# A change to a kernel

A Trainium2 kernel in Tile. Each change is traced through the code before it is run; then its result is given, and at the end why.

## The inputs

From the reference program:

~~~python
D_MODEL = 1024
BATCH = 1
SEQ = 256
DEPTH = 1
MIX_WIDTH = D_MODEL
SGU_GROUPS = 4
SGU_CH = D_MODEL // 8
SGU_WIDTH = SGU_GROUPS * SGU_CH
CHUNK = 128
DIFF_HEADS = 4
DIFF_QK_DIM = D_MODEL // 16
DIFF_V_DIM = 2 * DIFF_QK_DIM
DIFF_QK_WIDTH = DIFF_HEADS * 2 * DIFF_QK_DIM
DIFF_WIDTH = DIFF_HEADS * DIFF_V_DIM
Q_BLOCK = 128
IN_WIDTH = 2 * SGU_WIDTH + 2 * DIFF_QK_WIDTH + DIFF_WIDTH
MEM_LEN = 256
MEM_HEADS = 4
MEM_HEAD_DIM = D_MODEL // MEM_HEADS
MEM_WIDTH = MEM_HEADS * MEM_HEAD_DIM
N_GROUPS = 4
EXPERTS_PER_GROUP = 8
N_EXPERTS = N_GROUPS * EXPERTS_PER_GROUP
TOP_K = 2
D_EXPERT = D_MODEL // 2
EXPERT_BLOCK = 128
RMS_EPS = 1e-6
LN_EPS = 1e-5
DEPTH_2 = 2
N_A_LAYERS = (DEPTH_2 + 1) // 2
N_B_LAYERS = DEPTH_2 - N_A_LAYERS
HEAD_DIM = 64
MEM_WIDTH_2 = MEM_HEADS * HEAD_DIM
PRIMARY_WIDTH = D_MODEL - MEM_WIDTH_2
B_HEADS = PRIMARY_WIDTH // HEAD_DIM
CONV_CH = PRIMARY_WIDTH
CONV_WIDTH = 31
D_FF = 256 * ((8 * D_MODEL // 3 + 255) // 256)
MOBA_BLOCK = 256
def setup_inputs(seed=0):
    out = dict(first_inputs(seed))
    for name, value in second_inputs(seed + 1).items():
        if name != "x":
            out[name + "_2"] = value
    return out
def setup_inputs(seed=0):
    import zlib
    import numpy as np
    out = dict(_drawn_inputs(seed))
    spreads = {}
    factors = {'sgu_ln_b': 4.055,
     'lambda_k1': 4.47,
     'lambda_q2': 4.519,
     'norm_xq': 2.751,
     'norm_mem': 3.775,
     'b_router_group': 18.62,
     'b_router_expert': 7.278,
     'ffn1_norm_g_2': 8.0,
     'mix_norm_g_2': 8.0,
     'mem_norm_g_2': 8.0,
     'mem_q_norm_g_2': 8.0,
     'mem_k_norm_g_2': 8.0,
     'ffn2_norm_g_2': 8.0,
     'a_dw_bias_2': 33.752,
     'a_ln_g_2': 64.0,
     'a_ln_b_2': 64.0,
     'kv_norm_g_2': 36.081,
     'k_norm_g_2': 33.023,
     'b_q_norm_g_2': 40.185}
    for name, (base, spread) in spreads.items():
        noise = np.random.default_rng([zlib.crc32(name.encode()), seed]).standard_normal(out[name].shape)
        drawn = base * np.exp(spread * noise) if base else spread * noise
        out[name] = __import__('jax').numpy.asarray(drawn.astype(out[name].dtype))
    for name, factor in factors.items():
        out[name] = (out[name] * factor).astype(out[name].dtype)
    return out
~~~

## The kernel

This version passes the check below. Parts that the changes do not touch are left out, as marked.

~~~python
import math
from contextlib import ExitStack
import concourse.bass as bass
import concourse.tile as tile
from concourse import mybir
from concourse._compat import with_exitstack
from concourse.masks import make_identity
F32 = mybir.dt.float32
F32R = mybir.dt.float32r
I32 = mybir.dt.int32
AF = mybir.ActivationFunctionType
ALU = mybir.AluOpType
AX = mybir.AxisListType
PSUM = bass.MemoryType.PSUM
P = 128
D = 1024
S = 256
NEG = -1.0e30
PIECES = 4
HALF = "half"
_MAGIC = 1.5 * 2.0**23
_FREQ = [1.0 / 500000.0 ** (i / 8.0) for i in range(8)]
def _parts(x, n, bits):
    out = []
    for _ in range(n):
        m, e = math.frexp(x)
        v = math.ldexp(round(math.ldexp(m, bits)), e - bits)
        out.append(v)
        x -= v
    return out
_TURN = _parts(1.0 / (2.0 * math.pi), 4, 11)
_ROWS = [
# ... lines 33 to 37 left out
class K:
    def __init__(self, ctx, tc, a, out):
        self.tc, self.nc, self.a, self.out = tc, tc.nc, a, out
        nc = self.nc
        E = ctx.enter_context
        self.const = E(tc.tile_pool(name="const", bufs=1))
        self.small = E(tc.tile_pool(name="small", bufs=4))
        self.xs = E(tc.tile_pool(name="xs", bufs=4))
        self.rings = [(E(tc.tile_pool(name="ring", bufs=3)), 3)]
        self.ps = E(tc.tile_pool(name="ps", bufs=4, space=PSUM))
        self.ring2 = E(ExitStack())
        self.sp = None
        self.n = self.turn = 0
        self.ident = self.const.tile([P, P], F32, name="ident")
        make_identity(nc, self.ident)
        self.ones = self.const.tile([P, P], F32, name="ones")
        nc.gpsimd.memset(self.ones, 1.0)
        self.mhalf = self.const.tile([P, 16], F32, name="mhalf")
        nc.gpsimd.memset(self.mhalf, -0.5)
        self.X = self.const.tile([P, 2, D], F32, name="X")
    def name(self, s):
        self.n += 1
        return f"{s}_{self.n}"
    def mm(self, out, l, r, start, stop):
        self.nc.tensor.matmul(out, l, r, start=start, stop=stop, skip_group_check=True)
    def bank(self, tag="mm"):
        return self.ps.tile([P, 512], F32, tag=tag, name=self.name(tag), bufs=4)
    def rsqrt(self, out, in_, scale, eps, w):
        nc = self.nc
        t = self.small.tile([P, 16], F32, tag="rsq", name=self.name("rsq"))
        nc.vector.tensor_scalar(t[: in_.shape[0], :w], in_, scale, eps, op0=ALU.mult, op1=ALU.add)
        nc.gpsimd.tensor_tensor(out=out, in0=t[: in_.shape[0], :w], in1=self.mhalf[: in_.shape[0], :w], op=ALU.pow)
    def first_rows(self):
        nc, a = self.nc, self.a
        g0 = self.const.tile([16, P], F32, name="g0")
        for i, nm in enumerate(("norm_mix", "norm_mem")):
            nc.sync.dma_start(g0[8 * i : 8 * i + 8, :], a[nm].rearrange("a (r p) -> (a r) p", p=P))
        self.G0 = self.const.tile([P, 16], F32, name="G0")
        t = self.bank()
        nc.tensor.transpose(t[:, :16], g0, self.ident[:16, :16])
        nc.vector.tensor_copy(self.G0, t[:, :16])
    def rows_to_partitions(self):
        nc, a = self.nc, self.a
        g1 = self.const.tile([P, P], F32, name="g1")
        g2 = self.const.tile([32, P], F32, name="g2")
        nc.gpsimd.memset(g1, 0.0)
        nc.gpsimd.memset(g2, 0.0)
        for tile_, rows in ((g1, _ROWS), (g2, _ROWS2)):
            for nm, r, n in rows:
                src = a[nm]
                if len(src.shape) == 2:
                    src = src.rearrange("a d -> (a d)")
                nc.scalar.dma_start(tile_[r : r + n, :], src.rearrange("(r p) -> r p", p=P))
        rows = [a[nm][l : l + 1, :] for l in range(2) for nm in ("mem_q_norm_g_2", "mem_k_norm_g_2")]
        rows += [a["k_norm_g_2"].rearrange("(o d) -> o d", o=1), a["b_q_norm_g_2"]]
        for i, r in enumerate(rows):
            for h in range(2):
                nc.scalar.dma_start(g2[18 + i : 19 + i, h * 64 : h * 64 + 64], r)
        self.G = self.const.tile([P, P], F32, name="G")
        self.G2 = self.const.tile([P, 32], F32, name="G2")
# ... lines 98 to 101 left out
        nc.vector.tensor_copy(self.G2, t[:, P : P + 32])
        self.grow = {nm: r for nm, r, _ in _ROWS}
    def load(self, src, pieces=1):
        n = src.shape[1]
        v = self.raw().rearrange("p (a b) -> p a b", a=n)
        for i in range(pieces):
            c = slice(i * n // pieces, (i + 1) * n // pieces)
            self.nc.sync.dma_start(v[:, c], src[:, c])
        return v
    def raw(self):
        order = [r for r, n in self.rings for _ in range(n)]
        self.turn += 1
        return order[self.turn % len(order)].tile([P, 2048], F32, tag="raw", name=self.name("raw"))
    def split(self, v):
        nc = self.nc
        k, n = v.shape[1], v.shape[2]
        hi = self.sp.tile([P, 2048], F32R, tag="hi", name=self.name("hi"))
        lo = self.sp.tile([P, 2048], F32R, tag="lo", name=self.name("lo"))
        v = v.rearrange("p a b -> p (a b)")
        for i in range(PIECES):
            c = slice(i * 2048 // PIECES, (i + 1) * 2048 // PIECES)
            nc.scalar.activation(hi[:, c], v[:, c], AF.Copy)
            nc.vector.tensor_tensor(out=lo[:, c], in0=v[:, c], in1=hi.bitcast(F32)[:, c], op=ALU.subtract)
        return hi.rearrange("p (a b) -> p a b", a=k), lo.rearrange("p (a b) -> p a b", a=k)
    def wcols(self, w, c0, n=256, pieces=1):
        self.wcols_last = self.split(self.load(w[:, c0 : c0 + n].rearrange("(k p) n -> p k n", p=P), pieces))
        return self.wcols_last
    def wrows(self, w, r0, c0=0, n=1024):
        kk = 2048 // n
        return self.split(self.load(w[r0 : r0 + kk * P, c0 : c0 + n].rearrange("(k p) n -> p k n", p=P)))
    def xpair(self):
        return tuple(self.xs.tile([P, 8, S], F32R, tag="x", name=self.name("x")) for _ in range(2))
    def hilo(self, hi, lo, src, scale=None):
        nc = self.nc
        if scale is None:
            h = nc.scalar.activation(hi, src, AF.Copy)
            l = nc.vector.tensor_tensor(out=lo, in0=src, in1=hi.bitcast(F32), op=ALU.subtract)
        else:
            h = nc.scalar.activation(hi, src, AF.Copy, scale=scale)
            l = nc.vector.scalar_tensor_tensor(out=lo, in0=src, scalar=scale, in1=hi.bitcast(F32), op0=ALU.mult, op1=ALU.subtract)
        return h.ins, l.ins
    def xT(self, X, outs, part=range(4)):
        nc = self.nc
        for k2 in part:
            b = self.bank()
            for kk in range(2):
                for t in range(2):
                    k = 2 * k2 + kk
                    nc.tensor.transpose(b[:, kk * S + t * P : kk * S + (t + 1) * P], X[:, t, k * P : (k + 1) * P], self.ident)
            for kk in range(2):
                k = 2 * k2 + kk
                for (h, l), g in outs:
                    self.behind = self.hilo(h[:, k, :], l[:, k, :], b[:, kk * S : (kk + 1) * S], g[:, k : k + 1])
    def gain(self, nm, l=0):
        r = self.grow[nm] + 8 * l
        return self.G[:, r : r + 8]
    def stats(self, X, behind=None):
        nc = self.nc
        if behind is not None:
            with self.tc.issue_after(behind[0]):
                return self.stats(X)
        ss = self.small.tile([P, 2], F32, tag="ss", name=self.name("ss"))
        rs = self.small.tile([P, 2], F32, tag="rs", name=self.name("rs"))
        for t in range(2):
            junk = self.small.tile([P, D], F32, tag="junk", name=self.name("junk"), bufs=1)
            nc.scalar.activation(junk, X[:, t, :], AF.Square, accum_out=ss[:, t : t + 1])
        self.rsqrt(rs, ss, 1.0 / D, 1e-6, 2)
        return rs
    def tokens_to_rows(self, rs):
        nc = self.nc
        b = self.bank()
        for t in range(2):
            dg = self.small.tile([P, P], F32, tag="diag", name=self.name("diag"), bufs=2)
            nc.vector.tensor_scalar(dg, self.ident, rs[:, t : t + 1], None, op0=ALU.mult)
            self.mm(b[:, t * P : (t + 1) * P], self.ones, dg, True, True)
        o = self.small.tile([P, S], F32, tag="rsb", name=self.name("rsb"), bufs=2)
        nc.scalar.activation(o, b[:, :S], AF.Copy)
        return o
    def proj_T(self, bank, w, x, js=(0, 1), k_outer=False, more=None):
        (wh, wl), (xh, xl) = w, x
        ks = range(8)
        order = [(k, j) for k in ks for j in js] if k_outer else [(k, j) for j in js for k in ks]
        for n, (k, j) in enumerate(order):
            if n == 4 and more is not None:
                more()
            o = bank[:, j * S : (j + 1) * S]
            c = slice(j * P, (j + 1) * P)
            self.mm(o, wh[:, k, c], xh[:, k, :], k == 0 and (j == 0 or not k_outer), False)
            self.mm(o, wh[:, k, c], xl[:, k, :], False, False)
            self.mm(o, wl[:, k, c], xh[:, k, :], False, k == 7)
    def wtok(self, w, c0):
        return [self.wrows(w, 512 * kk, c0, 512) for kk in range(2)]
    def tok512(self, w, c0, x, tag="mm", pre=None, more=None):
        banks = [[self.bank(tag)] for _ in range(2)]
        for kk in range(2):
            if kk and more is not None:
                more()
            self.proj_tok(banks, pre[kk] if pre else self.wrows(w, 512 * kk, c0, 512), x, 4 * kk, 4, kk == 0, kk == 1)
        return [b[0] for b in banks]
    def proj_tok(self, banks, w, x, k0, nk, first, last, width=512, halves=None, ts=(0, 1)):
        (wh, wl), (xh, xl) = w, x
        for hf in range(len(banks[0])) if halves is None else halves:
            c = slice(hf * width, (hf + 1) * width)
            for t in ts:
                ts_ = slice(t * P, (t + 1) * P)
                o = banks[t][hf][:, :width]
                for k in range(nk):
                    self.mm(o, xh[:, k0 + k, ts_], wh[:, k, c], first and k == 0, False)
                    self.mm(o, xh[:, k0 + k, ts_], wl[:, k, c], False, False)
                    self.mm(o, xl[:, k0 + k, ts_], wh[:, k, c], False, last and k == nk - 1)
    def add_ring(self, name, n, side=None):
        pool = self.ring2.enter_context(self.tc.tile_pool(name=name, bufs=n, side=side, reuse_waits="tile"))
        self.rings.append((pool, n))
    def out_proj(self, w, x, order=(0, 1, 2, 3), ahead=None):
        nc = self.nc
        banks = [[self.bank("acc") for _ in range(2)] for _ in range(2)]
# ... lines 218 to 222 left out
        if ahead is not None:
            ahead()
        def add(hf):
            for t in range(2):
                o = self.X[:, t, hf * 512 : (hf + 1) * 512]
                nc.vector.tensor_tensor(out=o, in0=banks[t][hf], in1=o, op=ALU.add)
        yield from self.last(banks, wt, x, 2 * order[3], 2, add)
    def last(self, banks, w, x, k0, nk, add):
        self.proj_tok(banks, w, x, k0, nk, False, True, halves=(0,))
        add(0)
        self.proj_tok(banks, w, x, k0, nk, False, True, halves=(1,), ts=(0,))
        yield HALF
        self.proj_tok(banks, w, x, k0, nk, False, True, halves=(1,), ts=(1,))
        add(1)
    def turn_over(self, gen, outs):
        for v in gen:
            if v is HALF:
                self.xT(self.X, outs, range(2))
        return lambda: self.xT(self.X, outs, range(2, 4))
def softmax_rows(k, src, n, scale, pool, tag, sum_out=None):
    nc = k.nc
    mx = k.small.tile([P, 4], F32, tag="smx", name=k.name("smx"))
    nc.vector.tensor_reduce(out=mx[:, 0:1], in_=src, axis=AX.X, op=ALU.max)
    if isinstance(scale, float):
        nc.vector.tensor_scalar(mx[:, 1:2], mx[:, 0:1], -scale, None, op0=ALU.mult)
    else:
        nc.vector.tensor_scalar(mx[:, 1:2], mx[:, 0:1], scale, -1.0, op0=ALU.mult, op1=ALU.mult)
    e = pool.tile([P, S], F32, tag=tag, name=k.name(tag))
    nc.scalar.activation(e[:, :n], src, AF.Exp, bias=mx[:, 1:2], scale=scale, accum_out=mx[:, 2:3])
    nc.vector.reciprocal(mx[:, 3:4], mx[:, 2:3])
    return e, mx[:, 3:4]
def step(*gens):
    for g in gens:
        next(g, None)
def drain(*gens):
    for g in gens:
        for _ in g:
            pass
class First:
    def __init__(self, k, ctx):
        self.k = k
        E, tc = ctx.enter_context, k.tc
        k.sp = E(tc.tile_pool(name="split1", bufs=2))
        self.wb = E(tc.tile_pool(name="mixb", bufs=1))
        self.w2 = E(tc.tile_pool(name="mix2", bufs=2))
        k.rings.append((E(tc.tile_pool(name="ring1", bufs=1)), 1))
    def tmp(self, nm, *shape):
        return self.w2.tile([P, *shape], F32, tag="w2k", name=self.k.name(nm), bufs=4)
    def constants(self, w1):
        k, nc, a = self.k, self.k.nc, self.k.a
        bias = w1.tile([P, 4, S], F32, name="alibi")
# ... lines 274 to 280 left out
        self.lng = w1.tile([P, 512], F32, name="lng")
        self.lnb = w1.tile([P, 512], F32, name="lnb")
        self.sgb = w1.tile([P, 4, P], F32, name="sgb")
# ... lines 284 to 286 left out
        self.sw = w1.tile([P, 4, P], F32, name="sw")
# ... lines 288 to 290 left out
        self.lq = w1.tile([1, 4, 64], F32, name="lq")
        for i, nm in enumerate(("lambda_q1", "lambda_k1", "lambda_q2", "lambda_k2")):
            nc.scalar.dma_start(self.lq[:, i, :], a[nm])
        k.rows_to_partitions()
    def lam(self, w1):
        k, nc, lq = self.k, self.k.nc, self.lq
        lm = w1.tile([1, 8], F32, name="lm")
        lp = w1.tile([1, 2, 64], F32, name="lp")
# ... lines 299 to 306 left out
        self.nlam = w1.tile([P, 1], F32, name="nlam")
        nc.vector.tensor_copy(self.nlam, b[:, 0:1])
    def head(self, h):
        k, nc, w2 = self.k, self.k.nc, self.w2
# ... lines 311 to 316 left out
        s = w2.tile([P, 2, 3 * P], F32, tag="ds", name=k.name("ds"))
        st = k.small.tile([P, 4, 2, 2], F32, tag="dst", name=k.name("dst"))
# ... lines 319 to 336 left out
        pT = w2.tile([P, 3, P], F32, tag="pT", name=k.name("pT"))
# ... lines 338 to 344 left out
        o = w2.tile([P, 2, P], F32, tag="do", name=k.name("do"))
# ... lines 346 to 355 left out
    def memory(self, m, mrs):
# ... lines 357 to 359 left out
        self.mkT = self.wb.tile([P, 8, S], F32, name="mkT")
        self.mv = self.wb.tile([P, 2, D], F32, name="mv")
# ... lines 362 to 370 left out
        for hf in range(2):
# ... lines 372 to 405 left out
    def run(self, sec):
        k, nc, a, tc = self.k, self.k.nc, self.k.a, self.k.tc
        X, w2 = k.X, self.w2
        w_in = a["w_in"][0]
        pool = tc.tile_pool(name="mixa", bufs=1, side="right")
        w1 = pool.__enter__()
        x = k.xpair()
        k.xT(X, [(x, k.G0[:, 0:8])])
        uT = w1.tile([P, 4, S], F32, name="uT")
        banks = [k.bank() for _ in range(2)]
        k.proj_T(banks[0], k.wcols(w_in, 0, pieces=4), x, k_outer=True)
        rs = k.stats(X)
        k.proj_T(banks[1], k.wcols(w_in, 256), x, (0,))
        rsb = k.tokens_to_rows(rs)
        rsb2 = rsb[:, None, :].broadcast_to([P, 2, S])
        self.rs8 = k.small.tile([P, 2], F32, tag="rs8", name="rs8")
# ... lines 422 to 429 left out
        vn = w1.tile([P, 2, 512], F32, name="vn")
        for t in range(2):
            v, sq = self.tmp("gv", 4, P), self.tmp("gsq", 4, P)
            st = k.small.tile([P, 16], F32, tag="gst", name=k.name("gst"))
# ... lines 434 to 445 left out
        M = k.load(a["mem"][0].rearrange("(t p) d -> p t d", p=P))
        self.qT = w1.tile([P, 4, S], F32, name="qT")
        self.kT = w1.tile([P, 4, S], F32, name="kT")
# ... lines 449 to 459 left out
        self.val = w1.tile([P, 2, 512], F32, name="val")
# ... lines 461 to 467 left out
        at = {2 * h + d: [] for h in range(4) for d in (0, 2, 3, 5)}
        for h in range(4):
            for d in (0, 2, 3, 5):
                at.setdefault(2 * h + d, []).append(heads[h])
        for i in range(12):
            step(*at.get(i, []))
            step(mem)
            if i == 1:
                wt = k.bank()
                swT = w1.tile([P, 4, P], F32, name="swT")
# ... lines 478 to 480 left out
            if i in (3, 5):
                g2 = (i - 3) // 2
                b = k.bank()
                for gg in range(2):
                    for t in range(2):
                        g = 2 * g2 + gg
                        k.mm(b[:, gg * S + t * P : gg * S + (t + 1) * P], vn[:, t, g * P : (g + 1) * P], swT[:, g, :], True, True)
                sg = self.tmp("sg", 2, 2, P)
                nc.vector.tensor_tensor(out=sg, in0=b.rearrange("p (g t c) -> p g t c", g=2, t=2),
# ... lines 490 to 494 left out
        drain(k.out_proj(a["w_out"][0], cat))
        pool.__exit__(None, None, None)
        k.add_ring("ring2", 4, "right")
        other = sec.mem_kv(0, w2)
# ... lines 499 to 503 left out
        def query(h):
            b = k.bank()
            k.proj_T(b, k.wcols(a["w_q_mem"][0], 256 * h), x, k_outer=h == 0)
            q = self.tmp("mq", 2, S)
            nc.scalar.activation(q, b.rearrange("p (a b) -> p a b", a=2), AF.Copy)
            heads.append(self.mem_head(h, q, rs16, "acc" if h < 2 else "mm"))
        rs = k.stats(X)
        rs16 = k.small.tile([P, 2], F32, tag="rs16", name="rs16")
# ... lines 512 to 526 left out
        step(out, heads[3])
        drain(out)
C = 64
class Moe:
    def __init__(self, k):
        self.k = k
    def route(self, w1, other):
        k, nc, a = self.k, self.k.nc, self.k.a
        X = k.X
        rev = w1.tile([P, 36], F32, name="rev")
        nc.gpsimd.iota(rev[:, :4], pattern=[[-1, 4]], base=4, channel_multiplier=0, allow_small_or_imprecise_dtypes=True)
        nc.gpsimd.iota(rev[:, 4:], pattern=[[-1, 32]], base=32, channel_multiplier=0, allow_small_or_imprecise_dtypes=True)
        self.iota = k.const.tile([P, P], F32, name="iota")
        nc.gpsimd.iota(self.iota, pattern=[[1, P]], base=0, channel_multiplier=0, allow_small_or_imprecise_dtypes=True)
        up = w1.tile([P, P], F32, name="up")
        nc.gpsimd.affine_select(out=up, in_=k.ones, pattern=[[1, P]], base=0, channel_multiplier=-1, compare_op=ALU.is_gt, fill=0.0)
        wr = w1.tile([P, 8, 36], F32, name="wr")
        nc.gpsimd.dma_start(wr[:, :, :4], a["w_router_group"][0].rearrange("(k p) n -> p k n", p=P))
        nc.gpsimd.dma_start(wr[:, :, 4:], a["w_router_expert"][0].rearrange("(k p) n -> p k n", p=P))
        br = w1.tile([P, 36], F32, name="br")
# ... lines 547 to 565 left out
        L = w1.tile([P, 2, 36], F32, name="L")
# ... lines 567 to 574 left out
        def bc(v, *shape):
            return v.broadcast_to([P, *shape])
        def first_max(x, n, mx, oh, rv):
            nc.vector.tensor_reduce(out=mx, in_=x, axis=AX.X, op=ALU.max)
            tt(out=oh, in0=x, in1=bc(mx[:, :, None], 2, n), op=ALU.is_equal)
            tt(out=oh, in0=oh, in1=bc(rv[:, None, :], 2, n), op=ALU.mult)
            nc.vector.tensor_reduce(out=f, in_=oh, axis=AX.X, op=ALU.max)
            tt(out=oh, in0=oh, in1=bc(f[:, :, None], 2, n), op=ALU.is_equal)
        def vec(nm, *shape):
            return w1.tile([P, *shape], F32, name=nm)
# ... lines 585 to 603 left out
        rb = k.bank()
        k.mm(rb[:, 0:32], up, A[:, 0, :], True, True)
        k.mm(rb[:, 32:64], k.ones, A[:, 0, :], False, False)
        k.mm(rb[:, 32:64], up, A[:, 1, :], False, True)
        k.mm(rb[:, 64:96], k.ones, A[:, 0, :], False, False)
        k.mm(rb[:, 64:96], k.ones, A[:, 1, :], False, True)
        self.slot = k.const.tile([P, 2, 32], F32, name="r_slot")
        nc.vector.scalar_tensor_tensor(out=self.slot, in0=rb[:, :64].rearrange("p (t e) -> p t e", t=2), scalar=1.0, in1=A,
# ... lines 612 to 615 left out
        self.most = k.const.tile([P, 1], I32, name="most")
# ... lines 617 to 625 left out
        self.W = k.const.tile([P, 2, 32], F32, name="r_W")
        tt(out=self.W, in0=o1, in1=o2, op=ALU.add)
    def onehot(self, w2, slot, n, j0=0):
        k, nc = self.k, self.k.nc
        c = S // n if n > 1 else P
        oh = w2.tile([P, 2, S], F32R, tag="oh", name=k.name("oh"))[:, :, : n * c]
        for t in range(2):
            nc.vector.tensor_tensor(out=oh[:, t, :].rearrange("p (e j) -> p e j", e=n), in0=slot[:, t, :, None].broadcast_to([P, n, c]),
                                    in1=self.iota[:, None, :c].broadcast_to([P, n, c]), op=ALU.is_equal)
        return oh
    def gather(self, w2, oh):
        k, nc = self.k, self.k.nc
        g = k.gain("norm_ffn")
        n = oh.shape[2]
        xg = w2.tile([P, 8, S], F32, tag="xg", name=k.name("xg"))[:, :, :n]
        for k2 in range(4):
            b = k.bank()
            for kk in range(2):
                i = 2 * k2 + kk
                for t in range(2):
                    for j, tx in enumerate((self.th, self.tl)):
                        k.mm(b[:, kk * n : (kk + 1) * n], tx[:, t, i * P : (i + 1) * P], oh[:, t, :], t == 0 and j == 0, t == 1 and j == 1)
            i = 2 * k2
            nc.vector.tensor_tensor(out=xg[:, i : i + 2, :], in0=b[:, : 2 * n].rearrange("p (a b) -> p a b", a=2),
                                    in1=g[:, i : i + 2][:, :, None].broadcast_to([P, 2, n]), op=ALU.mult)
        return xg
    def scatter_side(self, w2, oh, W):
        k, nc = self.k, self.k.nc
        b = k.bank()
        ohf = oh.bitcast(F32)
        for t in range(2):
            nc.tensor.transpose(b[:, t * P : (t + 1) * P], ohf[:, t, :], k.ident)
        n = W.shape[2]
        for t in range(2):
            k.mm(b[:, S : S + n], ohf[:, t, :], W[:, t, :], t == 0, t == 1)
        ohT = w2.tile([P, S], F32R, tag="ohT", name=k.name("ohT"))
        ws = w2.tile([P, 1], F32, tag="ws", name=k.name("ws"))
        nc.scalar.activation(ohT, b[:, :S], AF.Copy)
        for j in range(n):
            p = slice(j * (P // n), (j + 1) * (P // n))
            nc.vector.tensor_copy(ws[p, :], b[p, S + j : S + j + 1])
        return ohT, ws
    def hidden(self, w2, gb, ub):
        k, nc = self.k, self.k.nc
        h = w2.tile([P, 512], F32, tag="mh", name=k.name("mh"))
        nc.scalar.activation(h, gb, AF.Silu)
        nc.vector.tensor_tensor(out=h, in0=h, in1=ub, op=ALU.mult)
        return h
    def hidden_T(self, w2, h):
        k, nc = self.k, self.k.nc
        hb = k.bank()
        for f in range(4):
            nc.tensor.transpose(hb[:, f * P : (f + 1) * P], h[:, f * P : (f + 1) * P], k.ident)
        hT = w2.tile([P, 4, P], F32, tag="mhT", name=k.name("mhT"))
        nc.scalar.activation(hT, hb.rearrange("p (f s) -> p f s", f=4), AF.Copy)
        return hT
    def combine(self, w2, y, ohT, ws):
        k, nc = self.k, self.k.nc
        yh = w2.tile([P, D], F32R, tag="yh", name=k.name("yh"))
        yl = w2.tile([P, D], F32R, tag="yl", name=k.name("yl"))
        for hf in range(2):
            c = slice(hf * 512, (hf + 1) * 512)
            k.hilo(yh[:, c], yl[:, c], y[hf], ws)
        def go(halves=(0, 1)):
            for hf in halves:
                c = slice(hf * 512, (hf + 1) * 512)
                for t in range(2):
                    b = k.bank("acc")
                    k.mm(b, ohT[:, t * P : (t + 1) * P], yh[:, c], True, False)
                    k.mm(b, ohT[:, t * P : (t + 1) * P], yl[:, c], False, True)
                    nc.vector.tensor_tensor(out=k.X[:, t, c], in0=b, in1=k.X[:, t, c], op=ALU.add)
        return go
    def load(self, w, half, rows, pool=None):
        src = w[half * rows * P : (half + 1) * rows * P, :].rearrange("(k p) n -> p k n", p=P)
        if pool is None:
            return self.k.load(src)
        t = self.k.xs.tile([P, 8, S], F32, tag="x", name=self.k.name("oraw"))
        v = t.rearrange("p a b -> p (a b)").rearrange("p (a b) -> p a b", a=rows)
        self.k.nc.sync.dma_start(v, src)
        return v
    def pair(self, w2, e, xg, side, pending):
        k, nc, a = self.k, self.k.nc, self.k.a
        o = (e % 4) * C
        banks = []
        for nm in ("w_gate", "w_up"):
            b = k.bank()
            for half in range(2):
                w = [self.load(a[nm][0, e + j], half, 4) for j in range(2)]
                for i in range(4):
                    kk = 4 * half + i
                    for j in range(2):
                        k.mm(b[j * C : (j + 1) * C, :], xg[:, kk, o + j * C : o + (j + 1) * C], w[j][:, i, :], kk == 0, kk == 7)
            banks.append(b)
        h = self.hidden(w2, *banks)
        if pending is not None:
            pending()
        hT = self.hidden_T(w2, h)
        y = [k.bank("acc") for _ in range(2)]
        for hf in range(2):
            w = [k.load(a["w_down"][0, e + j, :, hf * 512 : (hf + 1) * 512].rearrange("(k p) n -> p k n", p=P)) for j in range(2)]
            for f in range(4):
                for j in range(2):
                    k.mm(y[hf][j * C : (j + 1) * C, :], hT[:, f, j * C : (j + 1) * C], w[j][:, f, :], f == 0, f == 3)
        return self.combine(w2, y, *side)
    def overflow(self, w2):
        k, nc, a, tc = self.k, self.k.nc, self.k.a, self.k.tc
        most = nc.values_load(self.most[0:1, 0:1], min_val=0, max_val=S)
        with tc.If(most > C):
            with tc.For_i(0, 32, 1) as e:
                se = w2.tile([P, 2, 1], F32, tag="se", name=k.name("se"))
                we = w2.tile([P, 2, 1], F32, tag="we", name=k.name("we"))
                nc.vector.tensor_copy(se, self.slot[:, :, bass.ds(e, 1)])
                nc.vector.tensor_copy(we, self.W[:, :, bass.ds(e, 1)])
                for r in range(2):
                    nc.vector.tensor_scalar(se, se, -float(C if r == 0 else P), None, op0=ALU.add)
                    oh = self.onehot(w2, se, 1)
                    xg = self.gather(w2, oh)
                    ohT, ws = self.scatter_side(w2, oh, we)
                    banks = []
                    for nm in ("w_gate", "w_up"):
                        b = k.bank()
                        for half in range(2):
                            w = self.load(a[nm][0, bass.ds(e, 1)].rearrange("o k n -> (o k) n"), half, 4)
                            for i in range(4):
                                k.mm(b, xg[:, 4 * half + i, :], w[:, i, :], half + i == 0, half + i == 4)
                        banks.append(b)
                    hT = self.hidden_T(w2, self.hidden(w2, *banks))
                    y = [k.bank("acc") for _ in range(2)]
                    for half in range(2):
                        w = self.load(a["w_down"][0, bass.ds(e, 1)].rearrange("o k n -> (o k) n"), half, 2)
                        for i in range(2):
                            for hf in range(2):
                                k.mm(y[hf], hT[:, 2 * half + i, :], w[:, i, hf * 512 : (hf + 1) * 512], half + i == 0, half + i == 2)
                    self.combine(w2, y, ohT, ws)()
    def run(self):
        k, nc, tc = self.k, self.k.nc, self.k.tc
        with ExitStack() as ctx:
            w2 = ctx.enter_context(tc.tile_pool(name="moe2", bufs=2, reuse_waits="tile"))
            k.rings.append((ctx.enter_context(tc.tile_pool(name="ring3", bufs=4, reuse_waits="tile")), 4))
            pending = None
            for q in range(8):
                oh = self.onehot(w2, self.slot[:, :, 4 * q : 4 * q + 4], 4)
                xg = self.gather(w2, oh)
                for p in range(2):
                    e = 4 * q + 2 * p
                    side = self.scatter_side(w2, oh[:, :, p * P : (p + 1) * P], self.W[:, :, e : e + 2])
                    pending = self.pair(w2, e, xg, side, pending)
                if q == 2:
                    pending()
                    pending = None
                    self.overflow(w2)
        del k.rings[1:]
        k.ring2.close()
        return pending
class Ffn:
    def __init__(self, k, w2, wg, wu, wd):
        self.k, self.w2, self.w = k, w2, (wg, wu, wd)
        self.pre = None
    def ahead(self):
        self.pre = [self.k.wcols(w, 0) for w in self.w[:2]]
    def run(self, x, more, stats, ahead=None):
        k, w2, nc = self.k, self.w2, self.k.nc
# ... lines 788 to 790 left out
        xh, xl = x
        def products(o, ws, kk, j, i, start):
            f = slice(j * P, (j + 1) * P)
            wh, wl = ws[i]
            k.mm(o, wh[:, kk, f], xh[:, kk, :], start, False)
            k.mm(o, wh[:, kk, f], xl[:, kk, :], False, False)
            k.mm(o, wl[:, kk, f], xh[:, kk, :], False, kk == 7)
        def gate_up(ws, j):
            b = k.bank()
            for i in range(2):
                for kk in range(8):
                    products(b[:, i * S : (i + 1) * S], ws, kk, j, i, kk == 0)
            return b
        def weights(c):
            return [k.wcols(w, 256 * c) for w in (wg, wu)]
        def hidden(banks):
            hh = w2.tile([P, 2, S], F32R, tag="hh", name=k.name("hh"))
            hl = w2.tile([P, 2, S], F32R, tag="hl", name=k.name("hl"))
            for j in range(2):
                g = w2.tile([P, S], F32, tag="g", name=k.name("g"), bufs=3)
                nc.vector.tensor_tensor(out=g, in0=banks[j][:, :S], in1=rsb, op=ALU.mult)
                nc.scalar.activation(g, g, AF.Silu)
                nc.vector.tensor_tensor(out=g, in0=g, in1=banks[j][:, S:], op=ALU.mult)
                k.hilo(hh[:, j, :], hl[:, j, :], g)
            return hh, hl
        def down(c, h):
            k.proj_tok(acc, k.wrows(wd, 256 * c), h, 0, 2, c == 0, False)
        def add(hf):
            for t in range(2):
                o = k.X[:, t, hf * 512 : (hf + 1) * 512]
                nc.vector.scalar_tensor_tensor(out=o, in0=acc[t][hf], scalar=half[:, t : t + 1], in1=o, op0=ALU.mult, op1=ALU.add)
        ws = self.pre or weights(0)
        b0 = [k.bank() for _ in range(2)]
        for kk in range(8):
            if kk == 2:
                more()
            for j in range(2):
                for i in range(2):
                    products(b0[j][:, i * S : (i + 1) * S], ws, kk, j, i, kk == 0 and i == 0)
        ws = weights(1)
        rs = stats()
        half = k.small.tile([P, 2], F32, tag="half", name=k.name("half"))
        nc.vector.tensor_scalar(half, rs, 0.5, None, op0=ALU.mult)
        yield
        b1 = [gate_up(ws, 0)]
        rsb = k.tokens_to_rows(rs)
        h = hidden(b0)
        b1.append(gate_up(ws, 1))
        prev = hidden(b1)
        down(0, h)
        yield
        for c in range(2, nch):
            ws = weights(c)
            h = hidden([gate_up(ws, j) for j in range(2)])
            down(c - 1, prev)
            prev = h
            yield
        w = k.wrows(wd, 256 * (nch - 1))
        if ahead is not None:
            ahead()
        yield from k.last(acc, w, prev, 0, 2, add)
def head_norm(k, pool, v, src, scale):
    nc = k.nc
    n = v.shape[1]
    sq = pool.tile([P, n, 64], F32, tag=f"hsq{n}", name=k.name("hsq"))
    st = k.small.tile([P, 32], F32, tag="hst", name=k.name("hst"))
    nc.scalar.activation(sq.rearrange("p h d -> p (h d)"), src, AF.Square, scale=scale)
    nc.scalar.activation(v.rearrange("p h d -> p (h d)"), src, AF.Copy, scale=scale)
    nc.vector.tensor_reduce(out=st[:, :n], in_=sq, axis=AX.X, op=ALU.add)
    k.rsqrt(st[:, 16 : 16 + n], st[:, :n], 1.0 / 64, 1e-6, n)
    nc.vector.tensor_tensor(out=v, in0=v, in1=st[:, 16 : 16 + n][:, :, None].broadcast_to([P, n, 64]), op=ALU.mult)
class Second:
    def __init__(self, k):
        self.k = k
        self.kv = []
    def mem_kv(self, l, w2):
        k, nc, a, w1 = self.k, self.k.nc, self.k.a, self.k.const
        M = k.load(a["mem_2"][0].rearrange("(t p) d -> p t d", p=P))
# ... lines 869 to 876 left out
        kT = w1.tile([P, 2, S], F32, name=f"nkT{l}")
        v = w1.tile([P, 2, S], F32, name=f"nv{l}")
        gg = w1.tile([P, 1], F32, name=f"ngg{l}")
        nc.vector.tensor_tensor(out=gg, in0=k.G2[:, 18 + 2 * l : 19 + 2 * l], in1=k.G2[:, 19 + 2 * l : 20 + 2 * l], op=ALU.mult)
        kk = w2.tile([P, 2, 4, 64], F32, tag="nk", name=k.name("nk"), bufs=1)
# ... lines 882 to 889 left out
        nc.scalar.activation(kT, pt.rearrange("p (i t) -> p i t", i=2), AF.Copy, scale=gg)
        self.kv.append((kT, v))
    def mem_attention(self, l, banks, rs, cat):
        k, nc, w2 = self.k, self.k.nc, self.w2
        kT, v = self.kv[l]
        q = w2.tile([P, 2, 4, 64], F32, tag="nk", name=k.name("nq"), bufs=1)
# ... lines 896 to 902 left out
        qT = w2.tile([P, 2, S], F32, tag="nqT", name=k.name("nqT"), bufs=1)
        nc.scalar.activation(qT, pt.rearrange("p (i t) -> p i t", i=2), AF.Copy)
        yield
        for i in range(2):
# ... lines 907 to 914 left out
            for j in range(2):
# ... lines 916 to 919 left out
                pT = w2.tile([P, 2, S], F32, tag="npT", name=k.name("npT"))
# ... lines 921 to 930 left out
    def softmax(self, src, n):
        e, rc = softmax_rows(self.k, src, n, 0.125, self.w2, "ne")
        self.k.nc.vector.tensor_scalar(e[:, :n], e[:, :n], rc, None, op0=ALU.mult)
        return e
    def conv_weights(self, c1):
        k, nc, a = self.k, self.k.nc, self.k.a
        src = a["a_dw_kernel_2"][0].rearrange("w o c -> w (o c)")
        self.wc = c1.tile([P, 6, 32], F32, name="wc")
        self.mask = c1.tile([P, 32], F32, name="cmask")
        nc.vector.tensor_reduce(out=self.mask, in_=k.ident.rearrange("p (s c) -> p c s", s=4), axis=AX.X, op=ALU.add)
        for half in range(2):
# ... lines 942 to 951 left out
    def conv(self, c1, x, more, cat, pre):
        k, nc, a = self.k, self.k.nc, self.k.a
        w_in = a["a_w_in_2"][0]
        h = c1.tile([P, 6, 288], F32, name="ch")
        y = c1.tile([P, 6, S], F32, name="cy")
# ... lines 957 to 959 left out
        def shifted(i0):
            h4 = c1.tile([P, 2, 4, 284], F32, tag="ch4", name=k.name("ch4"), bufs=2)
            for s in range(4):
                for b in range(4):
                    nc.scalar.dma_start(h4[32 * s : 32 * s + 32, :, b, :], h[32 * b : 32 * b + 32, i0 : i0 + 2, s : s + 284])
            h4s[i0], h4s[i0 + 1] = h4[:, 0], h4[:, 1]
        def taps(i):
            w = c1.tile([P, 4, 8, 32], F32, tag="wst", name=k.name("wst"), bufs=2)
            nc.gpsimd.tensor_tensor(out=w.rearrange("p g j c -> p (g j) c"), in0=self.wc[:, i, :, None].broadcast_to([P, 32, 32]),
                                    in1=self.mask[:, None, :].broadcast_to([P, 32, 32]), op=ALU.mult)
            return w
        def conv_pe(i, w):
            bk = k.bank()
            for j in range(8):
                for b in range(4):
                    k.mm(bk[32 * b : 32 * b + 32, :S], w[:, b, j, :], h4s[i][:, b, 4 * j : 4 * j + S], j == 0, j == 7)
            nc.scalar.activation(y[:, i, :], bk[:, :S], AF.Identity, bias=k.G2[:, i : i + 1])
        def glu(c, ba, bg):
            g = c1.tile([P, 2, S], F32, tag="cg", name=k.name("cg"))
            u = c1.tile([P, 2, S], F32, tag="cu", name=k.name("cu"))
            nc.vector.tensor_tensor(out=g, in0=bg.rearrange("p (a b) -> p a b", a=2), in1=rsb2, op=ALU.mult)
            nc.scalar.activation(g, g, AF.Sigmoid)
            nc.vector.tensor_tensor(out=u, in0=ba.rearrange("p (a b) -> p a b", a=2), in1=rsb2, op=ALU.mult)
            nc.vector.tensor_tensor(out=h[:, 2 * c : 2 * c + 2, 30:286], in0=u, in1=g, op=ALU.mult)
            shifted(2 * c)
# ... lines 985 to 1011 left out
        mean = c1.tile([P, S], F32, name="cmean")
# ... lines 1013 to 1022 left out
        rv = k.small.tile([P, 2], F32, tag="rs", name="crs")
# ... lines 1024 to 1031 left out
    def rope_tables(self, w1):
        k, nc, a = self.k, self.k.nc, self.k.a
        pi = w1.tile([P, 2], I32, name="pos_i")
        for t in range(2):
            nc.scalar.dma_start(pi[:, t : t + 1], a["positions_2"][0:1, t * P : (t + 1) * P].rearrange("o p -> p o"))
        gr = w1.tile([P, 2, 16], F32, name="rope_g")
        nc.scalar.dma_start(gr[:, 0, :], a["k_norm_g_2"].rearrange("(o d) -> o d", o=1)[:, :16].broadcast_to([P, 16]))
        nc.scalar.dma_start(gr[:, 1, :], a["b_q_norm_g_2"][:, :16].broadcast_to([P, 16]))
        fr = w1.tile([P, 8], F32, name="freq")
# ... lines 1041 to 1043 left out
        for i in range(2):
            g = w1.tile([P, 1], F32, name=f"rope_pg{i}")
# ... lines 1046 to 1051 left out
        pf = w1.tile([P, 2], F32, name="pos_f")
        nc.gpsimd.tensor_copy(pf, pi)
        ang = w1.tile([P, 2, 8], F32, name="ang")
        tt(out=ang, in0=pf[:, :, None].broadcast_to([P, 2, 8]), in1=fr[:, None, :].broadcast_to([P, 2, 8]), op=ALU.mult)
        ah = w1.tile([P, 2, 8], F32R, name="ang_h")
        al = w1.tile([P, 2, 8], F32, name="ang_l")
# ... lines 1058 to 1060 left out
        p = w1.tile([P, n, 16], F32, name="turn_p")
        r = w1.tile([P, n, 16], F32, name="turn_r")
# ... lines 1063 to 1069 left out
        f = w1.tile([P, 2, 16], F32, name="turns")
        q = w1.tile([P, 2, 16], F32, name="turns_r")
# ... lines 1072 to 1077 left out
        sc = w1.tile([P, 2, 2, 8], F32, name="sincos")
        nc.scalar.activation(sc.rearrange("p i t f -> p i (t f)"), f, AF.Sin, scale=6.283185)
        yield
        self.tab = w1.tile([P, 2, 2, 2, 2, 8], F32, name="rope_tab")
# ... lines 1082 to 1086 left out
    def rope(self, w1, v, t, which):
        k, nc = self.k, self.k.nc
        n = v.shape[1]
        r = w1.tile([P, 2, n, 16], F32, tag=f"rope{n}", name=k.name("rope"), bufs=2)
        tt = nc.vector.tensor_tensor
        for j in range(2):
            tb = self.tab[:, which, j, t].rearrange("p a f -> p (a f)")
            tt(out=r[:, j], in0=v[:, :, :16], in1=tb[:, None, :].broadcast_to([P, n, 16]), op=ALU.mult)
        tt(out=v[:, :, 0:8], in0=r[:, 1, :, 0:8], in1=r[:, 0, :, 8:16], op=ALU.subtract)
        tt(out=v[:, :, 8:16], in0=r[:, 1, :, 8:16], in1=r[:, 0, :, 0:8], op=ALU.add)
    def heads(self, w1, banks, h0, rs, which, dst):
# ... lines 1098 to 1100 left out
        for t in range(2):
            v = w1.tile([P, n, 64], F32, tag=f"bk{n}", name=k.name("bk"), bufs=2)
# ... lines 1103 to 1112 left out
    def keys(self, w1, x, rs):
        k, a = self.k, self.k.a
        self.kT = w1.tile([P, 6, S], F32, name="bkT")
        g1 = self.heads(w1, k.tok512(a["w_kv_2"], 0, x), 0, rs, 0, self.kT)
        step(g1)
        banks = [[k.bank()] for _ in range(2)]
        k.proj_tok(banks, k.wcols(a["w_kv_2"], 512), x, 0, 8, True, True, 256)
        g2 = self.heads(w1, [b[0][:, :S] for b in banks], 8, rs, 0, self.kT)
        step(g2)
        yield
        yield
        drain(g1, g2)
    def values(self, w1, x, rs):
        k, nc, a = self.k, self.k.nc, self.k.a
        self.v = w1.tile([P, 2, 768], F32, name="bv")
# ... lines 1128 to 1139 left out
    def head_pair(self, w1, i, cat):
# ... lines 1141 to 1154 left out
        for j in range(2):
# ... lines 1156 to 1159 left out
            pT = w1.tile([P, 3 * P], F32, tag="bpT", name=k.name("bpT"), bufs=3)
# ... lines 1161 to 1170 left out
    def attention(self, w1, x, more, xk, rsk, w_o, pre, ahead):
        k, nc, a = self.k, self.k.nc, self.k.a
        w = a["b_w_in_2"][0]
        self.qT = w1.tile([P, 6, S], F32, name="bqT")
# ... lines 1175 to 1200 left out
    def run(self, pending):
        k, nc, a, tc = self.k, self.k.nc, self.k.a, self.k.tc
        X = k.X
        with ExitStack() as ctx:
            E = ctx.enter_context
            k.sp = E(tc.tile_pool(name="split2", bufs=3, reuse_waits="tile"))
            w1 = E(tc.tile_pool(name="sec1", bufs=1, reuse_waits="tile"))
            self.w2 = w2 = E(tc.tile_pool(name="sec2", bufs=2, reuse_waits="tile"))
            F = {(n, l): Ffn(k, w2, *(a[f"ffn{n}_w_{m}_2"][l] for m in ("gate", "up", "down"))) for n in (1, 2) for l in (0, 1)}
            fg = w1.tile([P, 8], F32, name="fg")
# ... lines 1211 to 1218 left out
            def both():
                r1 = k.stats(X, k.behind)
                with tc.issue_after(k.behind[1]):
                    for t in range(2):
                        nc.vector.scalar_tensor_tensor(out=X[:, t, :], in0=X[:, t, :], scalar=r1[:, t : t + 1], in1=fgr, op0=ALU.mult, op1=ALU.mult)
                rs = k.stats(X)
                nc.vector.tensor_tensor(out=rs, in0=rs, in1=r1, op=ALU.mult)
                return rs
            def stats():
                return k.stats(X, k.behind)
            pre = []
            with tc.tile_pool(name="conv1", bufs=1, reuse_waits="tile") as c1:
# ... lines 1231 to 1242 left out
            b1 = E(tc.tile_pool(name="sec1b", bufs=1, reuse_waits="tile"))
# ... lines 1244 to 1246 left out
            self.identr = b1.tile([P, P], F32R, name="identr")
            nc.scalar.activation(self.identr, k.ident, AF.Copy)
            m = b1.tile([P, P], F32, name="maskf")
            self.maskr = b1.tile([P, P], F32R, name="maskr")
# ... lines 1251 to 1258 left out
            def shared():
                rsk.append(k.stats(X, k.behind))
                return rsk[0]
# ... lines 1262 to 1272 left out
            more = k.turn_over(out, [(x, k.gain("ffn2_norm_g_2", 1))])
            def store(hf):
                c = slice(hf * 512, (hf + 1) * 512)
                for t in range(2):
                    nc.sync.dma_start(k.out[0, t * P : (t + 1) * P, c], X[:, t, c])
# ... lines 1278 to 1281 left out
@with_exitstack
def body(ctx, tc, a, out):
    k = K(ctx, tc, a, out)
    nc = tc.nc
# ... lines 1286 to 1296 left out
def kernel(**inputs):
# ... lines 1298 to 1302 left out
    for name, v in inputs.items():
        v = np.ascontiguousarray(v)
        arrays[f"in_{name}_dram"] = v
        aps[name] = nc.dram_tensor(f"in_{name}_dram", v.shape, mybir.dt.from_np(v.dtype), kind="ExternalInput").ap()
    out = nc.dram_tensor("out_0_dram", (1, S, D), F32, kind="ExternalOutput").ap()
# ... lines 1308 to 1312 left out
~~~

## The check

Each version is built for the chip and then run in the instruction-level simulator with its race detector on. The run must end, and the outputs must be finite and agree with the reference within bounds. A version can fail by a data race, a semaphore race, a deadlock, NaN or inf, wrong values, a read of memory that it has not written, or a refusal by the build. The simulator fills memory that was never written with NaN and refuses most reads of bytes that still belong to an earlier tile. Tile gives a tile its slot at its first write; tiles of one tag take their slots in the order in which the code first writes them, while other ready work may be reordered; a deadlock over slots is found when the kernel is built.

## Change 1, to the kernel above

~~~diff
--- before.py
+++ after.py
@@ -1,5 +1,6 @@
 import math
 from contextlib import ExitStack
+from itertools import chain
 import concourse.bass as bass
 import concourse.tile as tile
 from concourse import mybir
@@ -527,6 +528,7 @@
         step(out, heads[3])
         drain(out)
 C = 64
+RING3 = 5
 class Moe:
     def __init__(self, k):
         self.k = k
@@ -703,14 +705,23 @@
         v = t.rearrange("p a b -> p (a b)").rearrange("p (a b) -> p a b", a=rows)
         self.k.nc.sync.dma_start(v, src)
         return v
-    def pair(self, w2, e, xg, side, pending):
-        k, nc, a = self.k, self.k.nc, self.k.a
+    def weights(self, e):
+        a = self.k.a
+        for nm in ("w_gate", "w_up"):
+            for half in range(2):
+                for j in range(2):
+                    yield self.load(a[nm][0, e + j], half, 4)
+        for hf in range(2):
+            for j in range(2):
+                yield self.k.load(a["w_down"][0, e + j, :, hf * 512 : (hf + 1) * 512].rearrange("(k p) n -> p k n", p=P))
+    def pair(self, w2, e, xg, side, pending, ws):
+        k = self.k
         o = (e % 4) * C
         banks = []
-        for nm in ("w_gate", "w_up"):
+        for _ in range(2):
             b = k.bank()
             for half in range(2):
-                w = [self.load(a[nm][0, e + j], half, 4) for j in range(2)]
+                w = [next(ws), next(ws)]
                 for i in range(4):
                     kk = 4 * half + i
                     for j in range(2):
@@ -722,7 +733,7 @@
         hT = self.hidden_T(w2, h)
         y = [k.bank("acc") for _ in range(2)]
         for hf in range(2):
-            w = [k.load(a["w_down"][0, e + j, :, hf * 512 : (hf + 1) * 512].rearrange("(k p) n -> p k n", p=P)) for j in range(2)]
+            w = [next(ws), next(ws)]
             for f in range(4):
                 for j in range(2):
                     k.mm(y[hf][j * C : (j + 1) * C, :], hT[:, f, j * C : (j + 1) * C], w[j][:, f, :], f == 0, f == 3)
@@ -760,20 +771,22 @@
     def run(self):
         k, nc, tc = self.k, self.k.nc, self.k.tc
         with ExitStack() as ctx:
+            k.rings.append((ctx.enter_context(tc.tile_pool(name="ring3", bufs=RING3, reuse_waits="tile")), RING3))
             w2 = ctx.enter_context(tc.tile_pool(name="moe2", bufs=2, reuse_waits="tile"))
-            k.rings.append((ctx.enter_context(tc.tile_pool(name="ring3", bufs=4, reuse_waits="tile")), 4))
             pending = None
+            pre = []
+            ahead = self.weights(0)
+            for _ in range(min(12, sum(n for _, n in k.rings))):
+                pre.append(next(ahead))
+            self.overflow(w2)
             for q in range(8):
                 oh = self.onehot(w2, self.slot[:, :, 4 * q : 4 * q + 4], 4)
                 xg = self.gather(w2, oh)
                 for p in range(2):
                     e = 4 * q + 2 * p
                     side = self.scatter_side(w2, oh[:, :, p * P : (p + 1) * P], self.W[:, :, e : e + 2])
-                    pending = self.pair(w2, e, xg, side, pending)
-                if q == 2:
-                    pending()
-                    pending = None
-                    self.overflow(w2)
+                    ws = chain(pre, ahead) if e == 0 else self.weights(e)
+                    pending = self.pair(w2, e, xg, side, pending, ws)
         del k.rings[1:]
         k.ring2.close()
         return pending
~~~

### Trace

1. The diff, in order.
 - `from itertools import chain` and `RING3 = 5`: one import and one module constant.
 - `weights(e)`: a new generator. It yields eight gate/up loads, then four down loads, all through `k.load`, so all use tag `raw` of the ring pools.
 - `pair`: takes `ws` and calls `next(ws)` where it used to load. PSUM tags `mm` and `acc` are unchanged.
 - `run`: `ring3` opens before `moe2` and has 5 slots instead of 4. Up to 12 loads for pair 0 go into `pre`, then comes `self.overflow(w2)`, then the loop over `q`. The old call at `q == 2`, with its `pending()` flush, is gone.

2. Is the order of weights the same in `pair` as in `weights`? The generator runs name, half, j. `pair` runs `for _ in range(2)`, then `for half in range(2)`, and takes `w = [next(ws), next(ws)]`, which are j=0 and j=1. The first two items are gate half 0 for experts e and e+1; items 8 and 9 are `w_down` columns 0..511 for both. Shapes match: `w[j][:, i, :]` for i in 0..3 reads a `[P, 4, 512]` view of 2048 columns. Eight plus four items are consumed, exactly the twelve yielded, so no `StopIteration` arises.

3. Does `chain(pre, ahead)` repeat or lose an item? `pre` holds the first N items and `ahead` stands just after them. For e=0 the chain gives N and then 12−N. The choice is made by `if e == 0`, met once at q=0, p=0; the others, e = 2, 4, ..., 30, each get a new generator. Python evaluates nothing out of order here.

4. What about the removed flush? `pending()` and `pending = None` used to come before `overflow`. At the new place `pending` is already `None`, since no pair has run. The adds of `overflow` into `k.X` come from its own `combine(...)()`, and X is read and written by tracked accesses, so the order of adds changes but no add is lost. The first `pair` gets `None` and skips the call. `self.th` and `self.tl`, which `gather` reads, are written in the left-out part of `route`; no printed line of `run` writes them, before or after the change.

5. Space. `ring3` grows by one slot of 2048 floats, 8192 bytes per partition. Known sizes in bytes:
 - xs 4×8192 = 32768; ring 3×8192 = 24576; ring2 4×8192 = 32768; ring3 5×8192 = 40960. Together 131072.
 - `moe2`, per buffer: oh 2048, xg 8192, ohT 1024, mh 2048, mhT 2048, yh 4096, yl 4096 and about 96 of small tiles, which is 23648; twice that is 47296.
 - `const`: X 8192, layer 0 memory keys and values 4096, several 512-byte tiles and small ones, about 16700.
 - `small`: junk 4096, diag 1024, rsb 2048 and about 2 KiB of narrow tiles, about 9200.

 The sum is about 204300. The Trainium skill's SBUF page puts the usable size at about 208 KiB, 212992 bytes. Left-out lines may add to the total, so it cannot be formed exactly. What is printed fits.

6. How many slots does `pre` take? `sum(n for _, n in k.rings)` counts `ring` 3, `ring2` 4 (from `k.add_ring("ring2", 4, "right")`) and `ring3` 5: 12. Whether the entry for `ring1` (1) is still listed depends on left-out lines of `run` and `body`; with it the sum would be 13. In either case `min(12, ...)` is 12, and `pre` takes all twelve loads of pair 0. `raw()` walks `order[self.turn % len(order)]`, so twelve consecutive turns over 12 entries touch every slot once: three in `ring`, four in `ring2`, five in `ring3`. Tiles of earlier phases in those rings are read by instructions earlier in the code, so their slots come free. After the twelve DMA writes every slot is held by a `pre` tile.

7. Who releases those slots? A tile is released after all of its accessors. The only readers of a `pre` tile are the matmuls in `pair` for e=0, `k.mm(b[j * C : (j + 1) * C, :], xg[...], w[j][:, i, :], ...)`, and those of the down product. They stand in the code after `self.overflow(w2)`.

8. What does `overflow` request? Inside `tc.If(most > C)` and `tc.For_i(0, 32, 1)` it runs `w = self.load(a[nm][0, bass.ds(e, 1)]..., half, 4)`. `pool` is `None` there, so this is `return self.k.load(src)`, which is `raw()` from the same rings. One trip of the body traces two values of r, each with four gate/up loads and two down loads: 12 tiles. The first of them is the 13th request after the start of `pre`. With 12 entries it maps to the ring of `pre[0]`, and every slot of that ring holds a `pre` tile. With 13 entries a single slot is spare, and the block's other requests meet held ones; same end.

9. Could pair 0 run first and free the slots? The block of the `If` is scheduled as one discrete unit, so no matmul of pair 0 can be placed within it. The remaining escape is to place pair 0's gate matmuls before the whole `If`. They need a bank from `k.bank()`, tag `mm`, and their operand `xg` of tag `xg`. `overflow` writes tiles of these tags first: `oh` in `self.onehot(w2, se, 1)`, `xg` in `self.gather(w2, oh)`, and `mm` banks in `gather`, `scatter_side` and the gate loop. First writes within a tag follow code order, so pair 0's `oh`, `xg` and `mm` tiles cannot be written until those in `overflow` have been. The escape closes, and a cycle stands: the weight load in `overflow` waits for a `pre` slot; that slot waits for pair 0's matmuls; those wait for `overflow` to write its tiles of tags `oh`, `xg` and `mm`.

10. Does the condition at run time matter? If `most` were at most 64 the block would be skipped on the chip, but slots are assigned when the kernel is built, where the body is traced either way. The outcome does not depend on the data. In the earlier version the flush at q=2 left no unread weight tile: each `pair` had traced all reads of its loads before `overflow` was entered.

11. Other places. Putting `ring3` before `moe2` changes addresses. `hidden_T`, `combine` and `scatter_side` are untouched, and the DMAs of `weights` use the same queue, `nc.sync`, as before. No new engine operand appears.

12. Weighing. Space is plausible and weight order is right. The one certain fault is that twelve prefetched tiles fill the rings while `overflow`, placed between them and their readers, asks for more tiles from the same rings. This holds on every schedule, and the builder should meet it when it allocates slots. The forecast is a deadlock over slots, found at build. A space refusal through left-out tiles is a distant second.

Verdict before the run: it deadlocks (chance of passing: 4 in 100).

### Result

The version deadlocked.

~~~text
DeadlockException: Deadlock detected!
Tile raw_352_2806 (needed by I-2734, BassTileConditionalBlock from kernel.py::744) is waiting for a slot of tag 'raw' of pool 'ring2' (bufs=4); all of that tag's slots are held by raw_328_2696, raw_329_2698, raw_330_2700, raw_331_2702.
If the tiles on a line above must be live at the same time, raise bufs= for their tag or give some of them another tag.
  line 1321, in kernel: with tile.TileContext(nc) as tc:
~~~

## Trying a fix

Steps 6 to 9 found this: `raw_328` to `raw_331` are `pre[0]` to `pre[3]`, filling the four slots of `ring2`, and `raw_352`, the first load in `overflow`, is the 13th request over 12 entries. `overflow` needs slots that no `pre` tile holds.

~~~diff
--- before.py
+++ after.py
@@ -772,5 +772,5 @@
         k, nc, tc = self.k, self.k.nc, self.k.tc
         with ExitStack() as ctx:
-            k.rings.append((ctx.enter_context(tc.tile_pool(name="ring3", bufs=RING3, reuse_waits="tile")), RING3))
+            ring3 = (ctx.enter_context(tc.tile_pool(name="ring3", bufs=RING3, reuse_waits="tile")), RING3)
             w2 = ctx.enter_context(tc.tile_pool(name="moe2", bufs=2, reuse_waits="tile"))
             pending = None
@@ -779,5 +779,7 @@
             for _ in range(min(12, sum(n for _, n in k.rings))):
                 pre.append(next(ahead))
+            held, k.rings = k.rings, [ring3]
             self.overflow(w2)
+            k.rings = held + [ring3]
             for q in range(8):
                 oh = self.onehot(w2, self.slot[:, :, 4 * q : 4 * q + 4], 4)
~~~

`pre` now takes seven loads, from `ring` and `ring2`. `overflow` draws only on the five slots of `ring3`, and reads each weight tile before its next load. Pair 0 then takes five more loads over 12 entries; matmuls of items 0 to 5 can free slots before item 7 is needed. Space equals that of the failing version. Chance of passing: 85 in 100.

The patched version passed the check.

The run confirms that the deadlock is gone and that the pools fit; the patched version was not run on a chip. The patch cures the fault. It gives up part of the prefetch: seven loads of pair 0, not twelve, precede `overflow`, and the other five come after it. It also confines the weight loads of `overflow` to the five slots of `ring3`. No other printed place needs the same repair.

## Why change 1 failed

The deciding rule is Tile's release rule, which the printed code does not show: a slot is freed only after all accessors of its tile. Before the change, each `pair` of q = 0 to 2 traced its own loads and the matmuls that read them ahead of `overflow`, and the later pairs traced theirs after it, so no weight tile in the rings still waited for a reader placed after the conditional block.

On a chip. The build stops while the instructions are being ordered, so no program exists and nothing reaches a chip.

The trace in hindsight. Steps 6 to 9 decided it, by the real cause. Step 10 is right that no weight tile was left unread, but the flush it names is not the reason: `pending()` is `go` of `combine`, which reads no weight tile. The reason is the one after its colon. Step 6's open doubt over 12 or 13 entries is settled for 12 by the names in the message. Step 4's words that `self.th` and `self.tl` are written in `route` rest on left-out lines, which the runs do not settle. Step 5's space total was not formed in full, but the patched version keeps the same pools and passed, so they fit.

To carry over. When loads are issued ahead of a block that draws from the same ring, count the slots left free and find the readers that release the others; if a load of the block draws on a pool with no slot left for it, and those readers stand after the block and are kept behind it, as here by its other tags, the block cannot get a slot.
